# A change to a kernel

A Trainium2 kernel in raw Bass. Each change is traced through the code before it is run; then its result is given, and at the end why.

## The inputs

From the reference program:

~~~python
D_MODEL = 1024
BATCH = 1
SEQ = 1024
DEPTH = 1
N_ATTN_HEADS = 8
ATTN_HEAD_DIM = 64
N_KV_GROUPS = 2
Q_LORA_RANK = 256
N_IDX_HEADS = 8
IDX_HEAD_DIM = 64
TOPK_MAX = 256
Q_BLOCK = 128
N_BUCKETS = 32
MAX_DISTANCE = 128
N_REC_HEADS = 4
REC_HEAD_DIM = 128
CHUNK = 64
FFN_HIDDEN = -(-8 * D_MODEL // (3 * 256)) * 256
ATTN_WIDTH = N_ATTN_HEADS * ATTN_HEAD_DIM
KV_WIDTH = N_KV_GROUPS * ATTN_HEAD_DIM
IDX_Q_WIDTH = N_IDX_HEADS * IDX_HEAD_DIM
REC_WIDTH = N_REC_HEADS * REC_HEAD_DIM
IN_SPLITS = [Q_LORA_RANK, KV_WIDTH, KV_WIDTH, IDX_HEAD_DIM, N_IDX_HEADS,
             REC_WIDTH, REC_WIDTH, REC_WIDTH, REC_WIDTH, 2 * D_MODEL]
IN_WIDTH = sum(IN_SPLITS)
IN_POINTS = [int(p) for p in np.cumsum(IN_SPLITS)[:-1]]
EPS = 1e-6
kernel_name = "hybrid_dsa_hgrn2_gated_block"
_drawn_inputs = setup_inputs
def setup_inputs(seed: int = 0) -> dict:
    key = jax.random.key(seed)
    ks = jax.random.split(key, 20)
    f32 = jnp.float32
    def w(k, shape, fan_in):
        return jax.random.normal(k, shape, f32) * (fan_in ** -0.5)
    def gain(k, shape):
        return 1.0 + 0.02 * jax.random.normal(k, shape, f32)
    return {
        "x": jax.random.normal(ks[0], (BATCH, SEQ, D_MODEL), f32),
        "c": jax.random.normal(ks[1], (BATCH, D_MODEL), f32),
        "w_ada": w(ks[2], (DEPTH, D_MODEL, 6 * D_MODEL), D_MODEL),
        "b_ada": 0.02 * jax.random.normal(ks[3], (DEPTH, 6 * D_MODEL), f32),
        "norm1_w": gain(ks[4], (DEPTH, D_MODEL)),
        "w_in": w(ks[5], (DEPTH, D_MODEL, IN_WIDTH), D_MODEL),
        "q_norm_w": gain(ks[6], (DEPTH, Q_LORA_RANK)),
        "w_uq": w(ks[7], (DEPTH, Q_LORA_RANK, ATTN_WIDTH), Q_LORA_RANK),
        "w_uq_idx": w(ks[8], (DEPTH, Q_LORA_RANK, IDX_Q_WIDTH), Q_LORA_RANK),
        "rel_bias": 0.5 * jax.random.normal(ks[9], (N_BUCKETS, N_ATTN_HEADS), f32),
        "lb_logits": 0.5 * jax.random.normal(ks[10], (DEPTH + 1, REC_WIDTH), f32),
        "rec_norm_w": gain(ks[11], (DEPTH, REC_HEAD_DIM)),
        "w_branch_attn": w(ks[12], (DEPTH, ATTN_WIDTH, D_MODEL), ATTN_WIDTH),
        "w_branch_rec": w(ks[13], (DEPTH, REC_WIDTH, D_MODEL), REC_WIDTH),
        "w_out": w(ks[14], (DEPTH, D_MODEL, D_MODEL), D_MODEL),
        "norm2_w": gain(ks[15], (DEPTH, D_MODEL)),
        "w_ffn_gate": w(ks[16], (DEPTH, D_MODEL, FFN_HIDDEN), D_MODEL),
        "w_ffn_up": w(ks[17], (DEPTH, D_MODEL, FFN_HIDDEN), D_MODEL),
        "w_ffn_down": w(ks[18], (DEPTH, FFN_HIDDEN, D_MODEL), FFN_HIDDEN),
        "final_norm_w": gain(ks[19], (D_MODEL,)),
    }
def setup_inputs(seed=0):
    import zlib
    import numpy as np
    out = dict(_drawn_inputs(seed))
    spreads = {}
    factors = {'norm1_w': 5.87,
     'q_norm_w': 8.0,
     'lb_logits': 5.801,
     'rec_norm_w': 8.0,
     'norm2_w': 15.811,
     'final_norm_w': 7.777,
     'rel_bias': 6.254}
    for name, (base, spread) in spreads.items():
        noise = np.random.default_rng([zlib.crc32(name.encode()), seed]).standard_normal(out[name].shape)
        drawn = base * np.exp(spread * noise) if base else spread * noise
        out[name] = __import__('jax').numpy.asarray(drawn.astype(out[name].dtype))
    for name, factor in factors.items():
        out[name] = (out[name] * factor).astype(out[name].dtype)
    return out
~~~

## The kernel

This version passes the check below. Parts that the changes do not touch are left out, as marked.

~~~python
import math
from contextlib import ExitStack
import numpy as np
import concourse.bass as bass
from concourse import mybir
F32 = mybir.dt.float32
F32R = mybir.dt.float32r
I32 = mybir.dt.int32
U8 = mybir.dt.uint8
ALU = mybir.AluOpType
ACT = mybir.ActivationFunctionType
AX = mybir.AxisListType
P = 128
SEQ = 1024
D = 1024
# ... lines 16 to 25 left out
RH = 4
RW = RH * P
# ... lines 28 to 36 left out
class Ring:
# ... lines 38 to 40 left out
    def add(self, name, slot, src, dst, done, over=None):
# ... lines 42 to 58 left out
def build(nc, ctx, T):
    def sb(name, shape, dt=F32):
        return ctx.enter_context(nc.sbuf_tensor(name, shape, dt))
    def sem(name):
        return ctx.enter_context(nc.semaphore(name))
# ... lines 64 to 104 left out
    gb_rows = at(G0 + 11264, 2, D)
# ... lines 106 to 109 left out
    recT = at(G0, RH, SEQ)
# ... lines 111 to 152 left out
    lb = sb("lb", [P, RH])
    one_lb = sb("one_lb", [P, RH])
    lb_e = sb("lb_e", [P, 2 * RH])
# ... lines 156 to 167 left out
    g1_row = c_wide.rearrange("p k c -> p (k c)")
    g2_row = scan_gate[:, :]
# ... lines 170 to 173 left out
    pp = [ctx.enter_context(nc.psum_tensor(f"pp{i}", [P, 1024], F32)) for i in range(4)]
    bank = [pp[i // 2][:, (i % 2) * 512:(i % 2) * 512 + 512] for i in range(8)]
# ... lines 176 to 202 left out
    pj_full = sem("pj_full")
    pj_free = sem("pj_free")
# ... lines 205 to 227 left out
    ada_done = sem("ada_done")
    mod_read = sem("mod_read")
    gb_loaded = sem("gb_loaded")
# ... lines 231 to 243 left out
    lv_free = sem("lv_free")
# ... lines 245 to 252 left out
    grow_ready = sem("grow_ready")
# ... lines 254 to 294 left out
    x1_back = [sem(f"x1_back{t}") for t in range(NT)]
    dn_full = sem("dn_full")
    dn_gated = sem("dn_gated")
    x2_ready = sem("x2_ready")
    far_done = sem("far_done")
    sq5_done = sem("sq5_done")
    ssum5 = sem("ssum5")
    std5_done = sem("std5_done")
    y_ready = sem("y_ready")
    out_stored0 = sem("out_stored0")
    out_stored = sem("out_stored")
    fin_loaded = sem("fin_loaded")
    block = ctx.enter_context(nc.Block())
    G_A = 0
    G_B = G_A + NT
    G_UQI = G_B + 6
    G_UQ = G_UQI + 8
    G_RFQ = [G_UQ + 8, 0, 0, 0]
    G_RI = G_RFQ[0] + 4
    G_RFQ[1] = G_RI + 16
    G_RG = G_RFQ[1] + 4
    G_RFQ[2] = G_RG + 16
    G_GATE = [G_RFQ[2] + 4]
    G_RFQ[3] = G_GATE[0] + 8
    G_GATE += [G_RFQ[3] + 4 + 8 * q for q in range(3)]
    G_END = G_GATE[3] + 8
    ring = Ring(4)
    ADA_COLS = [D * part + HALF * j for part in (0, 1, 3, 4, 2, 5) for j in range(2)]
    def plan_ada(a, b):
        for j in range(a, b):
            for q in range(4):
                src = w_ada[2 * q * P:2 * (q + 1) * P, ADA_COLS[j]:ADA_COLS[j] + HALF].rearrange("(k p) c -> p k c", p=P)
                ring.add(("ada", j, q), q, src, ring_uq[q], (ada_done, 4 * j + q + 1))
    plan_ada(0, 4)
    for s, (name, c0, n) in enumerate((("cq0", C_CQ, P), ("cq1", C_CQ + P, P), ("v", C_V, P), ("wi", C_WI, NIH))):
        ring.add(name, s, wtile(w_in, c0, n), ring_flat[:, :, s * P:s * P + n], (pj_full, G_A + NT), range(4))
    for s, (name, c0) in enumerate((("k0", C_K), ("k1", C_K + HD), ("ki", C_KI))):
        ring.add(name, s, wtile(w_in, c0, HD), [ring_buf[:, s, :, 0:HD], ring_buf[:, s, :, HD:P]], (pj_full, G_B + 2 * s + 2))
    ring.add("uqi", 3, T["w_uq_idx"][0].rearrange("(k p) c -> p k c", p=P), ring_uq[3], (pj_full, G_UQI + 8))
    ring.add("uq", 0, T["w_uq"][0].rearrange("(k p) c -> p k c", p=P), ring_uq[0], (pj_full, G_UQ + 8))
    def plan_rf_rq(h, s):
        ring.add(("rf", h), s, wtile(w_in, C_RF + h * P), ring_buf[:, s], (pj_full, G_RFQ[h] + 2))
        ring.add(("rq", h), s + 1, wtile(w_in, C_RQ + h * P), ring_buf[:, s + 1], (pj_full, G_RFQ[h] + 4))
    def plan_pair(name, w, c0, which, done):
        for m in range(2):
            ring.add((name, m), 2 * which + m, wtile(w, c0 + m * P), ring_pair[which][:, :, m * P:(m + 1) * P], done, (2 * which, 2 * which + 1))
    def plan_gates(q, s0):
        for j in range(4):
            s = (s0 + j) % 4
            ring.add(("gate", q, j), s, wtile(w_in, C_GATE + (4 * q + j) * P), ring_buf[:, s], (pj_full, G_GATE[q] + 2 * j + 2))
    plan_rf_rq(0, 2)
    for j in range(2):
        plan_pair(("ri", j), w_in, C_RI + 256 * j, j, (pj_full, G_RI + NT * (j + 1)))
    plan_rf_rq(1, 0)
    for j in range(2):
        plan_pair(("rg", j), w_in, C_RG + 256 * j, 1 - j, (pj_full, G_RG + NT * (j + 1)))
    plan_rf_rq(2, 2)
    plan_gates(0, 0)
# ... lines 353 to 360 stand in the diff
    S_FF = S_WO + 2 * KD
    S_DN = S_FF + 2 * KF
    ST_DN = 2 * KD
    DN_LOOP = (KF - 2) // 4
    def raw_count(n):
        return 32 * (n // 4 + 1) if n < KD else 16 * (KD // 4) + 16 * (n // 4 + 1)
    def split_hi(act, n, i=0, per=0):
        act.wait_ge(raw_full[n % 4], i * (4 * per) + raw_count(n))
        if n >= 2:
            act.wait_ge(w_used, i * per + (n - 1))
        act.activation(w_hi[n % 2][:, :], raw[:, n % 4, :], ACT.Copy).then_inc(hi_ready, 1)
    def split_lo(dve, n, i=0, per=0):
        dve.wait_ge(hi_ready, i * per + (n + 1))
        dve.tensor_tensor(w_lo[n % 2][:, :], raw[:, n % 4, :], w_hi[n % 2][:, :].bitcast(F32), ALU.subtract).then_inc(lo_ready, 1)
    def split_product(out, pairs, start=True, stop=True):
        for k, (ah, al, bh, bl) in enumerate(pairs):
            nc.tensor.matmul(out, ah, bh, start=start and k == 0, stop=False)
            nc.tensor.matmul(out, ah, bl, start=False, stop=False)
            last = nc.tensor.matmul(out, al, bh, start=False, stop=stop and k == len(pairs) - 1)
        return last
    UNITS = 9
    ITEMS = [(b, h) for b in range(NT) for h in range(NH)]
    PT_GROUPS = [0]
    for b, h in ITEMS:
        PT_GROUPS.append(PT_GROUPS[-1] + (b + 4) // 4)
    @block.sync
    def _(sp):
        rows = [
            (V_C, T["c"].rearrange("o (r p) -> (o r) p", p=P), 8),
            (V_N1, T["norm1_w"].rearrange("o (r p) -> (o r) p", p=P), 8),
            (V_N2, T["norm2_w"].rearrange("o (r p) -> (o r) p", p=P), 8),
            (V_QN, T["q_norm_w"].rearrange("o (r p) -> (o r) p", p=P), 2),
            (V_RN, T["rec_norm_w"], 1),
            (V_LB, T["lb_logits"].rearrange("l (r p) -> (l r) p", p=P), 8),
            (V_BADA, T["b_ada"].rearrange("o (r p) -> (o r) p", p=P), 48),
        ]
        for r0, s, n in rows:
            sp.dma_start(vrows[r0:r0 + n, :], s).then_inc(vec_loaded, 16)
        for t in range(NT):
            sp.dma_start(x_tok[:, t, :], x_d[t]).then_inc(x_loaded[t], 16)
        sp.dma_start(mask_wide.bitcast(I32), T["level_masks"].rearrange("p (u t) -> p u t", u=8)).then_inc(mask_loaded, 16)
        def load(name):
            for signal, value in ring.free[name]:
                sp.wait_ge(signal, value)
            dst = ring.dst[name]
            for part in dst if isinstance(dst, list) else [dst]:
                sp.dma_start(part, ring.src[name]).then_inc(ring_full[ring.slot[name]], 16)
        def load_from(a, b):
            for name in ring.order[ring.order.index(a):ring.order.index(b)]:
                load(name)
        load_from(("ada", 0, 0), ("ada", 1, 0))
        sp.dma_start(rb_sb[:, :], T["rel_bias"]).then_inc(rb_loaded, 16)
        sp.dma_start(bk_sb, T["bucket_steps"]).then_inc(rb_loaded, 16)
        load_from(("ada", 1, 0), "uq")
        sp.wait_ge(brow_ready, 1)
        sp.dma_start(bias_d, brow[:, :]).then_inc(brow_stored, 16)
        sp.wait_ge(brow_stored, 16)
        sp.dma_start(bias_rev, bass.AP(bias_d.tensor, 0, [[1, P], [384, NH], [1, 256]])).then_inc(bias_loaded, 16)
        load_from("uq", ("ada", 9, 0))
# ... lines 420 to 430 stand in the diff
            if m >= 4:
                raw_free(m)
            for r in range(2):
                sp.dma_start(raw[:, m % 4, 4 * P * r:4 * P * (r + 1)].rearrange("p (k c) -> p k c", c=P),
                             wbr[r][:, :, m * P:(m + 1) * P]).then_inc(raw_full[m % 4], 16)
            if m == 3:
                sp.wait_ge(at_full, NT)
                for st in range(2):
                    sp.wait_ge(gate_stored[st], 16 * 16)
                for j in range(2):
                    sp.dma_start(gate_in[j], gv[:, j]).then_inc(gin_loaded[j], 16)
            if m >= 4:
                sp.wait_ge(y_gated, m - 3)
                sp.dma_start(gate_in[m % 2], gv[:, m - 2]).then_inc(gin_loaded[m % 2], 16)
        wo = T["w_out"][0].rearrange("(f p) c -> p f c", p=P)
        def out_tile(i):
            n = S_WO + i
            raw_free(n)
            sp.dma_start(raw[:, n % 4, :], wo[:, i % KD, :]).then_inc(raw_full[n % 4], 16)
        for i in range(4):
            out_tile(i)
            if i in (0, 1):
                sp.wait_ge(y_gated, 5 + i)
                sp.dma_start(gate_in[i], gv[:, 6 + i]).then_inc(gin_loaded[i], 16)
        sp.wait_ge(w_used, KD)
        for t in range(NT):
            sp.dma_start(x1[:, t, :], x_d[t]).then_inc(xr_loaded[t], 16)
        for i in range(4, 2 * KD):
            out_tile(i)
        wg = T["w_ffn_gate"][0].rearrange("(k p) c -> p k c", p=P)
        wu = T["w_ffn_up"][0].rearrange("(k p) c -> p k c", p=P)
        wd = T["w_ffn_down"][0].rearrange("(f p) c -> p f c", p=P)
        def ffn_tiles(i):
            for j in range(2):
                for m, w in enumerate((wg, wu)):
                    n = S_FF + 2 * j + m
                    sp.wait_ge(lo_ready, i * 4 + (n - 3))
                    sp.dma_start(raw[:, n % 4, :].rearrange("p (k c) -> p k c", c=P), w[:, :, bass.ds(i * 256 + j * P, P)]).then_inc(raw_full[n % 4], 16)
        ffn_tiles(0)
        with sp.Fori(1, KF // 2) as i:
            ffn_tiles(i)
        def down_steps(th, steps, i=0):
            for f in steps:
                n = S_DN + th * KF + f
                sp.wait_ge(lo_ready, i * 4 + (n - 3))
                sp.dma_start(raw[:, n % 4, :].unsqueeze(1), wd[:, bass.ds(i * 4 + f, 1), :]).then_inc(raw_full[n % 4], 16)
        down_steps(0, range(2))
        for hf in range(2):
            sp.wait_ge(x1_stored[hf], 16 * 4)
        sp.wait_ge(w_used, S_DN)
        for t in range(NT):
            sp.dma_start(x1b[:, t, :], x1_d[t]).then_inc(x1_back[t], 16)
        sp.dma_start(fin_row, T["final_norm_w"].rearrange("(o d) -> o d", o=1).broadcast_to([P, D])).then_inc(fin_loaded, 16)
        with sp.Fori(0, DN_LOOP) as i:
            down_steps(0, range(2, 6), i)
        down_steps(1, range(2))
        with sp.Fori(0, DN_LOOP) as i:
            down_steps(1, range(2, 6), i)
# ... lines 489 to 493 left out
    def _(pool):
# ... lines 495 to 513 left out
        for h in range(RH):
            pool.wait_ge(lb_ready, 1)
            pool.wait_ge(pj_free, G_RFQ[h] + 2)
            pool.tensor_scalar(sgT[h % 2], sgT[h % 2], one_lb[:, h:h + 1], lb[:, h:h + 1], ALU.mult, ALU.add).then_inc(f_ready, 1)
# ... lines 518 to 520 left out
            pool.tensor_scalar(kkT, sgT[h % 2], -1.0, 1.0, ALU.mult, ALU.add).then_inc(kk_ready, 1)
# ... lines 522 to 543 left out
        for i, (b, h) in enumerate(ITEMS):
# ... lines 545 to 547 left out
            pool.tensor_tensor(near[i % 2][:, 0:n], bias8[:, h, 256 - n:256], W[b][:, P * (b + 1) - n:P * (b + 1)],
                               ALU.add).then_inc(near_ready, 1)
        for t in range(NT):
            pool.wait_ge(res_gated, t + 1)
            pool.wait_ge(xr_loaded[t], 16)
            pool.tensor_tensor(x1[:, t, :], x1[:, t, :], res_tmp[t % 2], ALU.add).then_inc(x1_ready, 1)
        for t in range(NT):
            pool.wait_ge(dn_gated, t + 1)
            pool.wait_ge(x1_back[t], 16)
            pool.tensor_tensor(x1b[:, t, :], x1b[:, t, :], res2_tmp[t % 2], ALU.add).then_inc(x2_ready, 1)
# ... lines 558 to 563 left out
    def _(act):
# ... lines 565 to 569 left out
        def evac(g, out, in_, f=ACT.Copy, **kw):
            act.wait_ge(pj_full, g + 1)
            act.activation(out, in_, f, **kw).then_inc(pj_free, 1)
# ... lines 573 to 585 left out
        for t in range(NT):
            g = G_A + t
            act.wait_ge(pj_full, g + 1)
# ... lines 589 to 594 left out
            act.activation(wi[:, t, :], ps[:, 384:392], ACT.Copy, scale=(NIH ** -0.5) * (HD ** -0.5)).then_inc(pj_free, 1)
# ... lines 596 to 606 left out
        for b in SCORED:
            n = P * (b + 1)
            for h in range(NIH):
# ... lines 610 to 612 left out
                act.activation(relu_buf[i % 2][:, 0:n], pp[1 + i % 2][:, 0:n], ACT.Relu).then_inc(sc_relu, 1)
# ... lines 614 to 628 left out
                for t in range(NT):
                    g = g0 + j * NT + t
                    evac(g, dst[:, t, j * 256:(j + 1) * 256], bank[g % 2][:, 0:256], f)
        def logf(h):
            act.wait_ge(f_ready, h + 1)
            act.wait_ge(kk_ready, h + 1)
            act.activation(sgT[h % 2], sgT[h % 2], ACT.Ln).then_inc(g_ready, 1)
        def rec(h):
            act.wait_ge(cum_ready, h + 1)
            a3 = cumT.rearrange("p (c t) -> p c t", t=P)
            act.activation(decay[:, :].unsqueeze(2), a3[:, :, P - 1:P], ACT.Exp).then_inc(act_step, 1)
            steps[0] += 1
            for u in range(UNITS):
                n = h * UNITS + u
                if u == 0:
                    if n >= 2:
                        act.wait_ge(z_ready, n - 1)
                    act.activation(expT[n % 2], cumT, ACT.Exp).then_inc(exp_ready, 1)
                else:
                    act.wait_ge(diff_ready, h * (UNITS - 1) + u)
                    act.activation(expT[n % 2], expT[n % 2], ACT.Exp).then_inc(exp_ready, 1)
                if u == 2:
                    for k in range(2):
                        act.wait_ge(kl_full, 2 * h + k + 1)
                        act.activation(kl_tok[:, 4 * k:4 * k + 4, :], bank[2 + k].rearrange("p (c t) -> p c t", t=P),
                                       ACT.Copy).then_inc(kl_free, 1)
            for k in range(2):
                act.wait_ge(ro_full, 2 * h + k + 1)
                act.activation(ri_tok[:, 4 * k:4 * k + 4, h * P:(h + 1) * P], bank[2 + k].rearrange("p (c t) -> p c t", t=P),
                               ACT.Copy).then_inc(ro_free, 1)
        gT = gates_d.rearrange("(m p) t -> m p t", p=P)
        def gates(q):
            for j in range(8):
                g = G_GATE[q] + j
                if q or j >= 2:
                    act.wait_ge(gate_stored[j % 2], 16 * ((8 * q + j) // 2))
                evac(g, gate_out[j % 2], bank[g % 2], ACT.Sigmoid)
                act.wait_ge(pj_free, g + 1)
                act.dma_start(gT[4 * q + j // 2, :, (j % 2) * HALF:(j % 2 + 1) * HALF], gate_out[j % 2]).then_inc(gate_stored[j % 2], 16)
        rfq(0)
        logf(0)
        tokmajor(G_RI, ri_tok, ACT.Copy)
        rfq(1)
        tokmajor(G_RG, rg_tok, ACT.Silu)
        rec(0)
        logf(1)
        rfq(2)
        gates(0)
        rec(1)
        logf(2)
        rfq(3)
        gates(1)
        rec(2)
        logf(3)
        rec(3)
        act.wait_ge(ro_free, 2 * RH)
        act.activation(o_sq, ri_tok.rearrange("p t c -> p (t c)"), ACT.Square).then_inc(osq_ready, 1)
# ... lines 686 to 697 stand in the diff
            act.wait_ge(s_read, i + 1)
            if i >= 2:
                act.wait_ge(pt_full, PT_GROUPS[i - 1])
            if i >= 16:
                act.wait_ge(o_read, (i - 16) // NH + 1)
            act.activation(p_buf[i % 2][:, 0:n], s_buf[i % 2][:, 0:n], ACT.Exp, bias=nmax[:, i % 16:i % 16 + 1], scale=-1.0,
                           accum_out=rsum[:, i % 16:i % 16 + 1]).then_inc(p_ready, 1)
        def unload(i):
            b, h = ITEMS[i]
            if i >= 2:
                act.wait_ge(pv_full, i - 1)
            for k in range((b + 4) // 4):
                n = min(4, b + 1 - 4 * k)
                g = PT_GROUPS[i] + k
                act.wait_ge(pt_full, g + 1)
                act.activation(pT[i % 2][:, 4 * k:4 * k + n, :], bank[6 + g % 2][:, 0:n * P].rearrange("p (c t) -> p c t", t=P),
                               ACT.Copy).then_inc(pt_free, 1)
        def attn_out(b):
            act.wait_ge(at_full, b + 1)
            act.activation(attn_hi[:, :, b * P:(b + 1) * P], bank[b % 2].rearrange("p (c t) -> p c t", t=P), ACT.Copy).then_inc(attn_hi_ready, 1)
        for i in range(len(ITEMS)):
            softmax(i)
            if i >= 1:
                unload(i - 1)
            if i >= NH and i % NH == 6:
                attn_out(i // NH - 1)
        unload(len(ITEMS) - 1)
        attn_out(NT - 1)
        for m in range(KD):
            split_hi(act, m)
        def stationary_hi(st, src):
            hi = mix_hi if st < ST_DN else hid_hi
            act.activation(hi[st % 2][:, :], src, ACT.Copy).then_inc(st_hi, 1)
        def square(t):
            act.wait_ge(x1_ready, t + 1)
            if t:
                act.wait_ge(sq4_done, t)
            act.activation(sq_tmp, x1[:, t, :], ACT.Square, accum_out=ss[:, t:t + 1]).then_inc(sq4_done, 1)
            act.dma_start(x1_d[t], x1[:, t, :]).then_inc(x1_stored[t // 4], 16)
        def root(hf):
            act.wait_ge(ssum4, hf + 1)
            act.activation(rstd[:, 4 * hf:4 * hf + 4], ss[:, 8 + 4 * hf:12 + 4 * hf], ACT.Sqrt).then_inc(std4_done, 1)
        for i in range(2 * KD):
            th, k = divmod(i, KD)
            if i == 13:
                for t in range(4):
                    square(t)
            if i == 14:
                root(0)
            split_hi(act, S_WO + i)
            act.wait_ge(mix_ready, k + 1)
            stationary_hi(i, mixT[:, k * SEQ + th * HALF:k * SEQ + (th + 1) * HALF])
        split_hi(act, S_FF)
        split_hi(act, S_FF + 1)
        for g in range(2 * KD):
            hf, k = divmod(g, KD)
            if g == KD:
# ... lines 755 to 801 left out
    def _(pe):
# ... lines 803 to 818 left out
        def ada_chunk(j, out):
            for q in range(4):
                use(("ada", j, q))
                for k in range(2):
                    last = pe.matmul(out, c_wide[:, 2 * q + k, :], ring_uq[q][:, k, :], start=(q + k == 0), stop=(q == 3 and k == 1))
                last.then_inc(ada_done, 1)
        pe.wait_ge(cwide_ready, 1)
        for j in range(4):
            ada_chunk(j, bank[j])
        for g in range(16):
            hf, k = divmod(g, KD)
            pe.wait_ge(xn_ready, 4 * hf + 4)
            if g == 0:
                pe.wait_ge(mod_read, 4)
# ... lines 833 to 837 left out
        for t in range(NT):
# ... lines 839 to 841 left out
            if g >= 2:
                pe.wait_ge(pj_free, g - 1)
            product(bank[g % 2][:, 0:392], [(hT[:, k, t * P:(t + 1) * P], ring_flat[:, k, 0:392]) for k in range(KD)]).then_inc(pj_full, 1)
        def featmajor(g0, w, rhs, kn):
            for hf in range(2):
                g = g0 + hf
                pe.wait_ge(pj_free, g - 1)
                product(bank[g % 2], [(w(k), rhs[:, k, hf * HALF:(hf + 1) * HALF]) for k in range(kn)]).then_inc(pj_full, 1)
# ... lines 850 to 864 left out
        pe.wait_ge(pj_free, G_UQI + 8)
        for i, (b, h) in enumerate([(b, h) for b in SCORED for h in range(NIH)]):
# ... lines 867 to 869 left out
            for c0 in range(0, n, HALF):
                c1 = min(n, c0 + HALF)
                last = pe.matmul(pp[1 + i % 2][:, c0:c1], qiT[lo:lo + HD, h // 2, b * P:(b + 1) * P], kiT[lo:lo + HD, c0:c1], start=True, stop=True)
# ... lines 873 to 885 left out
        def tokmajor(name, g0):
            for j in range(2):
                w = ring_pair[ring.slot[((name, j), 0)] // 2]
                use(((name, j), 0))
                use(((name, j), 1))
                for t in range(NT):
                    g = g0 + j * NT + t
                    pe.wait_ge(pj_free, g - 1)
                    product(bank[g % 2][:, 0:256], [(hT[:, k, t * P:(t + 1) * P], w[:, k, :]) for k in range(KD)]).then_inc(pj_full, 1)
        def rec(h):
            q, nz = rqT[h % 2], 8 * h
            if h:
                pe.wait_ge(ro_free, 2 * h)
            else:
                pe.wait_ge(sc_relu, len(SCORED) * NIH)
                pe.wait_ge(bias_ready, 4)
            pe.wait_ge(z_ready, h * UNITS + 2)
            for k in range(2):
                turn4(bank[2 + k], [zT[nz % 2][:, c * P:(c + 1) * P] for c in range(4 * k, 4 * k + 4)]).then_inc(kl_full, 1)
            def level(u):
                a, r = (kkT, q) if u == 0 else (zT[(nz + u) % 2],) * 2
                for k in range(2):
                    g = 16 * h + 2 * u + k
                    if g >= 2:
                        pe.wait_ge(lv_free, g - 1)
                    for c in range(4 * k, 4 * k + 4):
                        last = pe.matmul(bank[6 + k][:, (c % 4) * P:(c % 4 + 1) * P], a[:, c * P:(c + 1) * P], r[:, c * P:(c + 1) * P], start=True, stop=True)
                    last.then_inc(lv_full, 1)
            level(0)
            pe.wait_ge(kl_free, 2 * h + 2)
            for k in range(2):
                for c in range(4 * k, min(4 * k + 4, NT - 1)):
                    last = pe.matmul(bank[4 + k][:, (c % 4) * P:(c % 4 + 1) * P], kl_tok[:, c, :], ri_tok[:, c, h * P:(h + 1) * P], start=True, stop=True)
                last.then_inc(u_full, 1)
            for u in range(1, 8):
                pe.wait_ge(z_ready, h * UNITS + u + 2)
                level(u)
            pe.wait_ge(lv_free, 16 * h + 16)
            pe.wait_ge(state_ready, h + 1)
            for k in range(2):
                for c in range(4 * k, 4 * k + 4):
                    pairs = [(pT_rec[:, c, :], ri_tok[:, c, h * P:(h + 1) * P])]
                    if c:
                        pairs.append((qaT[:, c * P:(c + 1) * P], states[:, c, :]))
                    last = product(bank[2 + k][:, (c % 4) * P:(c % 4 + 1) * P], pairs)
                last.then_inc(ro_full, 1)
        def gates(q):
            for j in range(4):
                one_tile(("gate", q, j), G_GATE[q] + 2 * j)
        rfq(0)
        tokmajor("ri", G_RI)
        rfq(1)
        tokmajor("rg", G_RG)
        rec(0)
        rfq(2)
        gates(0)
        rec(1)
        rfq(3)
        gates(1)
# ... lines 945 to 959 stand in the diff
            h, k = divmod(n, 2)
            if n >= 2:
# ... lines 962 to 969 stand in the diff
            if i >= 2:
                pe.wait_ge(s_read, i - 1)
            for c0 in range(0, n, HALF):
                c1 = min(n, c0 + HALF)
                last = pe.matmul(pp[1 + i % 2][:, c0:c1], qT[lo:lo + HD, h // 2, b * P:(b + 1) * P], kt[lo:lo + HD, c0:c1], start=True, stop=True)
            last.then_inc(s_full, 1)
        def turn(i):
            b, h = ITEMS[i]
            pe.wait_ge(p_ready, i + 1)
            for k in range((b + 4) // 4):
                g = PT_GROUPS[i] + k
                if g >= 2:
                    pe.wait_ge(pt_free, g - 1)
                turn4(bank[6 + g % 2], [p_buf[i % 2][:, c * P:(c + 1) * P] for c in range(4 * k, min(4 * k + 4, b + 1))]).then_inc(pt_full, 1)
        def weigh(i):
            b, h = ITEMS[i]
            pe.wait_ge(pt_free, PT_GROUPS[i + 1])
            if h == 0 and b >= 2:
                pe.wait_ge(attn_lo_ready, b - 1)
            product(bank[b % 2][:, h * HD:(h + 1) * HD],
                    [(pT[i % 2][:, c, :], v_tok[:, c, (h // 4) * HD:(h // 4 + 1) * HD]) for c in range(b + 1)]).then_inc(pv_full, 1)
        def attn_out(b):
            pe.wait_ge(o_read, b + 1)
            turn4(bank[b % 2], [attn_tok[:, m * P:(m + 1) * P] for m in range(4)]).then_inc(at_full, 1)
        for i in range(len(ITEMS) + 2):
            if i < len(ITEMS):
                scores(i)
            if 1 <= i <= len(ITEMS):
                turn(i - 1)
            if i >= 2:
                weigh(i - 2)
                if ITEMS[i - 2][1] == 3 and i - 2 >= NH:
                    attn_out(ITEMS[i - 2][0] - 1)
        attn_out(NT - 1)
        pe.wait_ge(attn_lo_ready, NT)
        for m in range(KD):
            pe.wait_ge(lo_ready, m + 1)
            if m >= 2:
                pe.wait_ge(y_gated, m - 1)
            for r, (hi, lo) in enumerate(((attn_hi, attn_lo), (rec_hi, rec_lo))):
                for hf in range(2):
                    cols = slice(hf * HALF, (hf + 1) * HALF)
                    w = [slice((4 * r + k) * P, (4 * r + k + 1) * P) for k in range(4)]
                    last = split_product(bank[4 * (m % 2) + 2 * r + hf],
                                         [(w_hi[m % 2][:, w[k]], w_lo[m % 2][:, w[k]], hi[:, k, cols], lo[:, k, cols]) for k in range(4)])
                last.then_inc(w_used if r else y_full, 1)
        def rows(n, ah, al, full, start=False, stop=False, gated=None):
            for t in range(4):
                a = slice(t * P, (t + 1) * P)
                if gated:
                    pe.wait_ge(gated[0], gated[1] + t)
                for dh in range(2):
                    cols = slice(dh * HALF, (dh + 1) * HALF)
                    last = split_product(bank[2 * t + dh], [(ah[:, a], al[:, a], w_hi[n % 2][:, cols], w_lo[n % 2][:, cols])], start, stop)
                if t == 3:
                    last.then_inc(w_used, 1)
                elif stop:
# ... lines 1027 to 1079 left out
    def _(dve):
# ... lines 1081 to 1095 left out
        dve.tensor_scalar(ss[:, 8:16], ss[:, 0:8], 1.0 / D, EPS, ALU.mult, ALU.add).then_inc(ssum1, 1)
        dve.wait_ge(vcol_ready, 1)
        lb0, lb1 = vcol[:, V_LB:V_LB + RH], vcol[:, V_LB + RH:V_LB + 2 * RH]
        link(dve.tensor_tensor(lb[:, :], lb0, lb1, ALU.max))
        dve.tensor_tensor(lb_e[:, 0:RH], lb0, lb[:, :], ALU.subtract)
        dve.tensor_tensor(lb_e[:, RH:2 * RH], lb1, lb[:, :], ALU.subtract).then_inc(lb_ready, 1)
# ... lines 1102 to 1106 left out
        link(dve.tensor_tensor(one_lb[:, :], lb_e[:, 0:RH], lb_e[:, RH:2 * RH], ALU.add))
        link(dve.reciprocal(one_lb[:, :], one_lb[:, :]))
        link(dve.tensor_tensor(lb[:, :], lb_e[:, 0:RH], one_lb[:, :], ALU.mult))
        dve.tensor_scalar(one_lb[:, :], lb[:, :], -1.0, 1.0, ALU.mult, ALU.add).then_inc(lb_ready, 1)
        def mod_columns(j):
            dve.wait_ge(ada_done, 4 * j + 4)
            for c in range(4):
                link(dve.tensor_tensor(vrows[:, :], bank[j if j < 4 else j % 2][:, c * P:(c + 1) * P], ident[:, :], ALU.mult))
                ins = dve.tensor_reduce(mod[:, 4 * j + c:4 * j + c + 1], vrows[:, :], AX.X, ALU.add)
                if c < 3:
                    link(ins)
            ins.then_inc(mod_read, 1)
            dve.wait_ge(mod_read, j + 1)
        dve.wait_ge(ident_ready, 1)
        for j in range(4):
            mod_columns(j)
        link(dve.tensor_tensor(mod[:, 0:16], mod[:, 0:16], vcol[:, V_BADA:V_BADA + 16], ALU.add))
        link(dve.tensor_scalar(gain1[:, :], mod[:, 8:16], 1.0, None, ALU.add))
        link(dve.tensor_tensor(gain1[:, :], gain1[:, :], vcol[:, V_N1:V_N1 + KD], ALU.mult))
        for g in range(16):
            hf, k = divmod(g, KD)
            dve.wait_ge(tr_full, g + 1)
            dve.tensor_scalar(hT[:, k, hf * HALF:(hf + 1) * HALF], bank[2 + g % 4], gain1[:, k:k + 1], mod[:, k:k + 1],
                              ALU.mult, ALU.add).then_inc(tr_free, 1)
        dve.wait_ge(pj_free, G_A + NT)
        dve.tensor_scalar(ss[:, 24:32], ss[:, 16:24], 1.0 / LORA, EPS, ALU.mult, ALU.add).then_inc(ssum2, 1)
# ... lines 1133 to 1144 left out
        for b in SCORED:
            n = P * (b + 1)
            for h in range(NIH):
# ... lines 1148 to 1150 left out
                else:
                    dve.wait_ge(sc_added, i)
                    ins = dve.scalar_tensor_tensor(W[b], relu_buf[i % 2][:, 0:n], wi[:, b, h:h + 1], W[b], ALU.mult, ALU.add)
# ... lines 1154 to 1175 left out
        def cumulate(h):
# ... lines 1177 to 1179 left out
            dve.tensor_tensor_scan(cumT, scan_gate[:, :], sgT[h % 2], 0.0, ALU.mult, ALU.add).then_inc(cum_ready, 1)
        def rec(h):
            q, nz = rqT[h % 2], 8 * h
            def weigh(u):
# ... lines 1184 to 1186 left out
                if u == 0:
                    if h:
                        dve.wait_ge(ro_full, 2 * h)
                    else:
                        dve.wait_ge(pj_free, G_RFQ[h] + 4)
# ... lines 1192 to 1196 left out
                    if h:
                        dve.wait_ge(lv_full, 16 * h)
                    dve.tensor_tensor(z, kkT, e, ALU.mult).then_inc(z_ready, 1)
                    return
                if u == 3:
                    dve.wait_ge(kl_full, 2 * h + 2)
                elif u > 3:
                    dve.wait_ge(lv_full, 16 * h + 2 * (u - 2))
                m = P >> (u - 1)
                z4, e4, k4, q4 = (a.rearrange("p (b two m) -> p b two m", two=2, m=m) for a in (z, e, kkT, q))
                dve.tensor_tensor(z4[:, :, 0, :], k4[:, :, 0, :], e4[:, :, 0, :], ALU.mult)
                dve.tensor_tensor(z4[:, :, 1, :], q4[:, :, 1, :], e4[:, :, 1, :], ALU.mult).then_inc(z_ready, 1)
            def place(u):
                for k in range(2):
                    g = 16 * h + 2 * u + k
                    dve.wait_ge(lv_full, g + 1)
                    dve.copy_predicated(pT_rec[:, 4 * k:4 * k + 4, :], lvl_mask[:, u, :].unsqueeze(1).broadcast_to([P, 4, P]),
                                        bank[6 + k].rearrange("p (c t) -> p c t", t=P)).then_inc(lv_free, 1)
            for u in range(3):
                weigh(u)
            weigh(3)
            place(0)
            for c in range(NT - 1):
                if c % 4 == 0:
                    dve.wait_ge(u_full, 2 * h + c // 4 + 1)
                add = bank[4 + c // 4][:, (c % 4) * P:(c % 4 + 1) * P]
                if c == 0:
                    link(dve.tensor_copy(states[:, 1, :], add))
                else:
                    ins = dve.scalar_tensor_tensor(states[:, c + 1, :], states[:, c, :], decay[:, c:c + 1], add, ALU.mult, ALU.add)
                    if c < NT - 2:
                        link(ins)
                    else:
                        ins.then_inc(state_ready, 1)
            for u in range(4, UNITS):
                place(u - 3)
                weigh(u)
            place(6)
            place(7)
        topk((2, 3))
        cumulate(0)
        topk((4, 5))
        rec(0)
        cumulate(1)
        topk((6, 7), 0, ROUNDS_6)
        rec(1)
        cumulate(2)
        topk((6, 7), ROUNDS_6)
        rec(2)
        cumulate(3)
        rec(3)
        dve.wait_ge(osq_ready, 1)
        link(dve.tensor_reduce(ss[:, 32:64], o_sq.rearrange("p (n c) -> p n c", c=P), AX.X, ALU.add))
        dve.tensor_scalar(ss[:, 32:64], ss[:, 32:64], 1.0 / P, EPS, ALU.mult, ALU.add).then_inc(ssum3, 1)
        dve.wait_ge(std3_done, 1)
        link(dve.reciprocal(rstd[:, 32:64], rstd[:, 32:64]))
        o3 = at(F0, NT * RH, P)
# ... lines 1254 to 1265 stand in the diff
            cols = slice(k * HALF, (k + 1) * HALF)
            dve.wait_ge(rt_free, n + 1)
            dve.scalar_tensor_tensor(rec_lo[:, h, cols], bank[2 + n % 2], vcol[:, V_RN:V_RN + 1], rec_hi[:, h, cols].bitcast(F32),
                                     ALU.mult, ALU.subtract).then_inc(rt_lo, 1)
# ... lines 1270 to 1275 stand in the diff
            far = max(0, n - 256)
            dve.wait_ge(s_full, i + 1)
            dve.wait_ge(near_ready, i + 1)
            if i >= 2:
                dve.wait_ge(p_ready, i - 1)
            top = nmax[:, i % 16:i % 16 + 1]
            start = 3.0e38
            if far:
                start = far_max[:, i % 2:i % 2 + 1]
                dve.tensor_tensor_reduce(out=s_buf[i % 2][:, 0:far], in0=pp[1 + i % 2][:, 0:far], in1=W[b][:, 0:far], scale=-(HD ** -0.5),
                                         scalar=3.0e38, op0=ALU.add, op1=ALU.min, accum_out=start).then_inc(far_done, 1)
                dve.wait_ge(far_done, i - 2 * NH + 1)
            dve.tensor_tensor_reduce(out=s_buf[i % 2][:, far:n], in0=pp[1 + i % 2][:, far:n], in1=near[i % 2][:, 0:n - far], scale=-(HD ** -0.5),
                                     scalar=start, op0=ALU.add, op1=ALU.min, accum_out=top).then_inc(s_read, 1)
        def attn_norm(b):
            dve.wait_ge(pv_full, NH * (b + 1))
            if b:
                dve.wait_ge(at_full, b)
            link(dve.reciprocal(rinv[:, :], rsum[:, NH * (b % 2):NH * (b % 2) + NH]))
            dve.tensor_tensor(attn_tok.rearrange("p (h c) -> p h c", c=HD), bank[b % 2].rearrange("p (h c) -> p h c", c=HD),
                              rinv[:, :].unsqueeze(2).broadcast_to([P, NH, HD]), ALU.mult).then_inc(o_read, 1)
        def attn_rest(b):
            dve.wait_ge(attn_hi_ready, b + 1)
            cols = slice(b * P, (b + 1) * P)
            dve.tensor_tensor(attn_lo[:, :, cols], bank[b % 2].rearrange("p (c t) -> p c t", t=P), attn_hi[:, :, cols].bitcast(F32),
                              ALU.subtract).then_inc(attn_lo_ready, 1)
        for i in range(len(ITEMS)):
            read_scores(i)
            if i >= NH and i % NH == 7:
                attn_rest(i // NH - 1)
            if i >= NH and i % NH == 3:
                attn_norm(i // NH - 1)
        attn_norm(NT - 1)
        attn_rest(NT - 1)
        split_lo(dve, 0)
        split_lo(dve, 1)
        for m in range(KD):
            dve.wait_ge(gin_loaded[m % 2], 16 * (m // 2 + 1))
            if m:
                dve.wait_ge(mix_ready, m)
            for r in range(2):
                dve.wait_ge(w_used if r else y_full, m + 1)
                ins = dve.tensor_tensor(y_tmp[:, r, :], pp[2 * (m % 2) + r][:, :], gate_in[m % 2][:, r, :], ALU.mult)
            ins.then_inc(y_gated, 1)
            dve.wait_ge(y_gated, m + 1)
            dve.tensor_tensor(mixT[:, m * SEQ:(m + 1) * SEQ], y_tmp[:, 0, :], y_tmp[:, 1, :], ALU.add).then_inc(mix_ready, 1)
            split_lo(dve, m + 2)
        def stationary_lo(st, src, i=0):
            hi, lo = (mix_hi, mix_lo) if st < ST_DN else (hid_hi, hid_lo)
            dve.wait_ge(st_hi, i * 4 + (st + 1))
            dve.tensor_tensor(lo[st % 2][:, :], src, hi[st % 2][:, :].bitcast(F32), ALU.subtract).then_inc(st_lo, 1)
        def gate_rows(t, full, last_step, tmp, gate, gated, added):
            if t % 4 == 3:
                dve.wait_ge(w_used, last_step)
            else:
                dve.wait_ge(full, 3 * (t // 4) + t % 4 + 1)
            if t >= 2:
                dve.wait_ge(added, t - 1)
            dve.tensor_tensor(tmp[t % 2], pp[t % 4][:, :], gate, ALU.mult).then_inc(gated, 1)
        def gate_res(t):
            gate_rows(t, res_full, S_WO + KD * (t // 4 + 1), res_tmp, g1_row, res_gated, x1_ready)
        def norm2(hf):
            dve.wait_ge(sq4_done, 4 * hf + 4)
            dve.tensor_scalar(ss[:, 8 + 4 * hf:12 + 4 * hf], ss[:, 4 * hf:4 * hf + 4], 1.0 / D, EPS, ALU.mult, ALU.add).then_inc(ssum4, 1)
# ... lines 1340 to 1362 left out
        def h2_read(g):
# ... lines 1364 to 1367 left out
            dve.tensor_scalar(h2_tmp[g % 2], bank[4 + g % 4], gain2[:, k:k + 1], mod[:, 16 + k:17 + k], ALU.mult, ALU.add).then_inc(t2_read, 1)
# ... lines 1369 to 1402 left out
        def gate_down(t):
            gate_rows(t, dn_full, S_DN + KF * (t // 4 + 1), res2_tmp, g2_row, dn_gated, x2_ready)
        def final_norm(hf):
            dve.wait_ge(sq5_done, 4 * hf + 4)
            dve.tensor_scalar(ss[:, 24 + 4 * hf:28 + 4 * hf], ss[:, 16 + 4 * hf:20 + 4 * hf], 1.0 / D, EPS, ALU.mult, ALU.add).then_inc(ssum5, 1)
# ... lines 1408 to 1461 left out
~~~

## The check

Each version is built for the chip and then run in the instruction-level simulator with its race detector on. The run must end, and the outputs must be finite and agree with the reference within bounds. A version can fail by a data race, a semaphore race, a deadlock, NaN or inf, wrong values, a read of memory that it has not written, or a refusal by the build. The simulator fills memory that was never written with NaN and refuses most reads of bytes that still belong to an earlier tile.

## Change 1, to the kernel above

~~~diff
--- before.py
+++ after.py
@@ -353,8 +353,8 @@
     plan_rf_rq(3, 0)
     plan_gates(1, 2)
     plan_gates(2, 2)
-    plan_gates(3, 2)
     plan_ada(4, 12)
+    plan_gates(3, 0)
     SCORED = list(range(TOPK // P, NT))
     TR_X, TR_CQ = 0, 16
     S_WO = KD
@@ -420,11 +420,11 @@
         sp.wait_ge(ro_full, 2 * RH)
         for r, c0 in enumerate((2 * D, 5 * D)):
             sp.dma_start(gb_rows[:, r, :], T["b_ada"][:, c0:c0 + D].broadcast_to([P, D])).then_inc(gb_loaded, 16)
-        load_from(("ada", 9, 0), ("ada", 11, 3))
-        load(("ada", 11, 3))
+        load_from(("ada", 9, 0), ("gate", 3, 3))
+        load(("gate", 3, 3))
         def raw_free(n):
             sp.wait_ge(lo_ready, n - 3)
-        sp.wait_ge(ada_done, 48)
+        sp.wait_ge(pj_full, G_END)
         gv = gates_d.rearrange("(g m p) t -> p m g t", g=2, p=P)
         wbr = [T[n][0].rearrange("(k p) c -> p k c", p=P) for n in ("w_branch_attn", "w_branch_rec")]
         for m in range(KD):
@@ -686,12 +686,12 @@
         gates(2)
         act.wait_ge(ssum3, 1)
         act.activation(rstd[:, 32:64], ss[:, 32:64], ACT.Sqrt).then_inc(std3_done, 1)
-        gates(3)
         for n in range(8):
             h, k = divmod(n, 2)
             act.wait_ge(rt_full, n + 1)
             act.activation(rec_hi[:, h, k * HALF:(k + 1) * HALF], bank[2 + n % 2], ACT.Copy,
                            scale=vcol[:, V_RN:V_RN + 1]).then_inc(rt_free, 1)
+        gates(3)
         def softmax(i):
             b, h = ITEMS[i]
             n = P * (b + 1)
@@ -945,15 +945,11 @@
         rec(2)
         rec(3)
         gates(2)
-        gates(3)
-        pe.wait_ge(pj_free, G_END)
+        pe.wait_ge(pj_free, G_GATE[3])
         for j in range(4, 8):
             if j >= 6:
                 pe.wait_ge(mod_read, j - 1)
             ada_chunk(j, bank[j % 2])
-        pe.wait_ge(lv_free, 16 * RH)
-        for j in range(8, 12):
-            ada_chunk(j, bank[j - 4])
         pe.wait_ge(ro_free, 2 * RH)
         pe.wait_ge(on_ready, 2)
         for n in range(2 * RH):
@@ -962,8 +958,13 @@
                 pe.wait_ge(rt_lo, n - 1)
             turn4(bank[2 + n % 2], [rg_tok[:, 4 * k + c, h * P:(h + 1) * P] for c in range(4)]).then_inc(rt_full, 1)
         pe.wait_ge(rt_lo, 2 * RH)
+        pe.wait_ge(lv_free, 16 * RH)
+        for j in range(8, 12):
+            ada_chunk(j, bank[j - 4])
+        pe.wait_ge(mod_read, 8)
+        gates(3)
         pe.wait_ge(grow_ready, 2)
-        pe.wait_ge(mod_read, 8)
+        pe.wait_ge(pj_free, G_END)
         def scores(i):
             b, h = ITEMS[i]
             n, lo, kt = P * (b + 1), HD * (h % 2), kT[h // 4]
@@ -1254,12 +1255,6 @@
         dve.tensor_tensor(o3, o3, rstd[:, 32:64].unsqueeze(2).broadcast_to([P, NT * RH, P]), ALU.mult).then_inc(on_ready, 1)
         dve.wait_ge(on_ready, 1)
         dve.tensor_tensor(rg_tok, ri_tok, rg_tok, ALU.mult).then_inc(on_ready, 1)
-        for j in range(4, 8):
-            mod_columns(j)
-        dve.wait_ge(gb_loaded, 32)
-        dve.wait_ge(ada_done, 48)
-        dve.tensor_tensor(g1_row, pp[2][:, :], gb_rows[:, 0, :], ALU.add).then_inc(grow_ready, 1)
-        dve.tensor_tensor(g2_row, pp[3][:, :], gb_rows[:, 1, :], ALU.add).then_inc(grow_ready, 1)
         dve.wait_ge(on_ready, 2)
         for n in range(2 * RH):
             h, k = divmod(n, 2)
@@ -1270,6 +1265,12 @@
         link(dve.tensor_tensor(mod[:, 16:32], mod[:, 16:32], vcol[:, V_BADA + 24:V_BADA + 40], ALU.add))
         link(dve.tensor_scalar(gain2[:, :], mod[:, 24:32], 1.0, None, ALU.add))
         link(dve.tensor_tensor(gain2[:, :], gain2[:, :], vcol[:, V_N2:V_N2 + KD], ALU.mult))
+        for j in range(4, 8):
+            mod_columns(j)
+        dve.wait_ge(gb_loaded, 32)
+        dve.wait_ge(ada_done, 48)
+        dve.tensor_tensor(g1_row, pp[2][:, :], gb_rows[:, 0, :], ALU.add).then_inc(grow_ready, 1)
+        dve.tensor_tensor(g2_row, pp[3][:, :], gb_rows[:, 1, :], ALU.add).then_inc(grow_ready, 1)
         def read_scores(i):
             b, h = ITEMS[i]
             n = P * (b + 1)
~~~

### Trace

1. The hunks in order.
- Ring plan: `plan_ada(4, 12)` now precedes `plan_gates(3, 0)`, whose start slot changes from 2 to 0.
- SP: the last load range ends at `("gate", 3, 3)`. The wait before the branch weights becomes `pj_full >= G_END`.
- ACT: `gates(3)` moves behind the eight-trip `rec_hi` loop.
- PE, first part: `gates(3)` leaves. The wait before ada chunks 4 to 7 becomes `pj_free >= G_GATE[3]`. Chunks 8 to 11 (banks 4 to 7) leave.
- PE, second part: chunks 8 to 11, `mod_read >= 8` and `gates(3)` come after the `rt_full` loop, then `grow_ready >= 2` and `pj_free >= G_END`.
- DVE: `mod_columns(4..7)` and the `g1_row`/`g2_row` adds leave their place before the `rec_lo` loop.
- DVE: the same lines reappear after the `gain2` computation.

2. Ring plan. `plan_gates(2, 2)` uses slots 2, 3, 0, 1. Ada chunk 4 then takes slots 0 to 3, with quarter q in slot q. Chunk 11 ends on slots 0 to 3, and gate 3 tiles j = 0 to 3 take slots 0 to 3, so PE uses tiles in planned order. `load_from("uq", ("ada", 9, 0))` stops at the same name as before. The body of `Ring.add` is left out, so how it forms `free` is not shown. The loads follow PE's new use order, which raises no suspicion by itself.

3. The constant `G_GATE[3]`. `G_GATE` is extended by `G_RFQ[3] + 4 + 8 * q`, so `G_GATE[3] = G_GATE[2] + 8`. After `gates(2)` the evacuation count can reach exactly `G_GATE[3]` without `gates(3)`. ACT's `gates(2)` stands before its `ssum3` wait and supplies those increments. This wait closes. Chunks 4 and 5 then write banks 0 and 1, which the evacuations have released.

4. PE chunks 4 to 7, by hand. The lines are `if j >= 6: pe.wait_ge(mod_read, j - 1)` and `ada_chunk(j, bank[j % 2])`.
- j = 4: bank 0, no wait. `ada_done` reaches 20.
- j = 5: bank 1, no wait. `ada_done` reaches 24.
- j = 6: waits for `mod_read >= 5`.
- j = 7: waits for `mod_read >= 6`.
Each `mod_columns(j)` adds 1 through `ins.then_inc(mod_read, 1)`. The early loop over j = 0 to 3 gives 4. The fifth increment must come from `mod_columns(4)`. Can DVE get there while PE stands at j = 6?

5. DVE after `rec(3)`. It computes `ss`, waits `std3_done`, and writes `o3` and `rg_tok`, so `on_ready` reaches 2. ACT supplies `std3_done` before its own `rec_hi` loop, so this part moves. Before the change, `mod_columns(4..7)` came next. Now `dve.wait_ge(on_ready, 2)` is followed by `for n in range(2 * RH)`, whose first trip executes `dve.wait_ge(rt_free, 1)`.

6. Who raises `rt_free`? ACT does, in its `rec_hi` loop: `act.wait_ge(rt_full, n + 1)`, then an activation with `.then_inc(rt_free, 1)`. For n = 0 it needs `rt_full >= 1`. PE raises `rt_full` with `turn4(bank[2 + n % 2], ...)`, which stands after chunks 4 to 7 in PE's program. PE is at the wait before chunk 6. The cycle is:
- PE waits for `mod_read >= 5`, value 4.
- DVE waits for `rt_free >= 1`, value 0, ahead of `mod_columns(4)`.
- ACT waits for `rt_full >= 1`, value 0, which only PE supplies.
The printed increments offer no other source for these three counts. Each engine has its own instruction stream and joins the others only by semaphores, as the Trainium skill's architecture page states, so nothing lets DVE pass its wait.

7. SP cannot help. Its loads of chunks 6 to 8 go on until slots depend on `ada_done` values that PE has not reached. After that SP waits too, and it raises none of the three counts. Pool's printed work at this point likewise increments none of them.

8. Remaining places. Even without the cycle, DVE would compute `mod[:, 16:32] + bias` and `gain2` before `mod_columns(4..7)` writes `mod[:, 16:32]`, since each call writes four columns from `4 * j`. That is a read of unwritten columns, and the later write would also drop the bias. DVE sits at the earlier `rec_lo` loop, so this read is never issued.

9. `gates(3)` on PE follows `mod_read >= 8`, so banks 0 and 1 would be free of DVE reads. ACT's `gates(3)` precedes the softmax, and SP's `G_END` wait and the `gate_stored` waits match 32 gate groups. Chunks 8 to 11 keep `lv_free >= 16 * RH`. No earlier fault shows here.

10. Weighing. Two faults stand: the wait cycle among PE, DVE and ACT, and the read of `mod[:, 16:32]` before its write. The cycle holds on every schedule, because program order alone makes it, and it is met first: DVE stops at n = 0 of the `rec_lo` loop, before the bad read. The forecast is a deadlock with PE at `mod_read >= 5`.

Verdict before the run: it deadlocks (chance of passing: 2 in 100).

### Result

The version deadlocked.

~~~text
DeadlockException: Deadlock detected!
simulate(): machine quiescent with 36 timeline(s) still parked — deadlock:
  core 0 I-1505: parked on SemWait { wait: SyncWait { sync_type: semaphore, id: 177, ant_name: Some("rt_full"), wait_mode: sem_ge_imm, wait_value: Some(1), wait_reg: None }, receive_overhead_ns: 8 }
  core 0 I-243: parked on SemWait { wait: SyncWait { sync_type: semaphore, id: 153, ant_name: Some("ada_done"), wait_mode: sem_ge_imm, wait_value: Some(25), wait_reg: None }, receive_overhead_ns: 0 }
  core 0 I-4231: parked on SemWait { wait: SyncWait { sync_type: semaphore, id: 154, ant_name: Some("mod_read"), wait_mode: sem_ge_imm, wait_value: Some(5), wait_reg: None }, receive_overhead_ns: 12 }
  core 0 I-709: parked on SemWait { wait: SyncWait { sync_type: semaphore, id: 183, ant_name: Some("s_read"), wait_mode: sem_ge_imm, wait_value: Some(1), wait_reg: None }, receive_overhead_ns: 35 }
[cut]
~~~

## Trying a fix

Step 6 found it: `mod_read` parked at 5 is PE before chunk 6, `rt_full` at 1 is ACT, and `ada_done` at 25 is SP. Moving `mod_columns(4..7)` ahead of the `rec_lo` loop supplies `mod_read`, and also mends step 8's early read of `mod[:, 16:32]`.

~~~diff
--- before.py
+++ after.py
@@ -1256,4 +1256,6 @@
         dve.wait_ge(on_ready, 1)
         dve.tensor_tensor(rg_tok, ri_tok, rg_tok, ALU.mult).then_inc(on_ready, 1)
+        for j in range(4, 8):
+            mod_columns(j)
         dve.wait_ge(on_ready, 2)
         for n in range(2 * RH):
@@ -1266,6 +1268,4 @@
         link(dve.tensor_scalar(gain2[:, :], mod[:, 24:32], 1.0, None, ALU.add))
         link(dve.tensor_tensor(gain2[:, :], gain2[:, :], vcol[:, V_N2:V_N2 + KD], ALU.mult))
-        for j in range(4, 8):
-            mod_columns(j)
         dve.wait_ge(gb_loaded, 32)
         dve.wait_ge(ada_done, 48)
~~~

DVE now consumes chunks 4 to 7 as PE produces them, so PE reaches `rt_full`; bias and `gain2` follow the column writes. The row adds must stay late, since `ada_done >= 48` needs chunks 8 to 11, behind PE's `rt_lo` wait. The risk is aliasing: `gates(3)` and the read of `gb_rows` now follow the writes of `rec_hi` and `rec_lo`, whose placement is left out. That leaves real doubt, but a pass is more likely. Chance of passing: 69 in 100.

The patched version passed the check.

The run confirms the ring order, the moved `gates(3)` and the late row adds in the simulator; the patched version was not run on a chip. The patch cures the fault and adds no wait. It gives up one part of the change, the late place of `mod_columns(4..7)`. The forecast's aliasing doubt rested on left-out placements, and the race detector found nothing there. No other printed place needs mending.

## Why change 1 failed

The rule comes from the code: three in-order streams each await a count raised only behind another's wait. Before the change, `mod_columns(4..7)` stood ahead of DVE's first wait for `rt_free`, so nothing that PE's chunk loop awaited from DVE lay behind a later step of PE.

The removed lines must go with the added ones, or the columns would be reduced twice.

A chip should hang too, since by the Trainium skill's architecture page the engines synchronize only through semaphores (not run).

The trace in hindsight. Step 6 decided it, with steps 4 and 5 supplying the counts; all three hold. The message confirms the PE and ACT waits; DVE's wait on `rt_free` is not among the printed entries and is inferred from the code. Step 2 left `Ring.add` open: the passing run shows the ring order workable in the simulator, and the SP count fits the load of chunk 7 quarter 0, whose slot chunk 6 must free. Step 7's remark on Pool covers printed lines only. Step 8's second fault was real in the code but never reached; the patched version lacks it, since `mod_columns` again precedes the bias add and `gain2`.

To carry over. When a block that raises a semaphore is moved behind another loop on its engine, trace each wait for that semaphore that needs the block's increments, and check that the loop now ahead of it needs nothing, directly or through a third engine, that the waiting engine raises only after that wait. Check too that readers of the block's output still come after it.
